# A change to a kernel

A Trainium2 kernel in raw Bass. Each change is traced through the code before it is run; then its result is given, and at the end why.

## The inputs

From the reference program:

~~~python
D_MODEL = 1024
BATCH = 1
SEQ = 1024
DEPTH = 2
PLE_DIM = 256
N_HEADS_DIFF = 4
DIFF_HEAD_DIM = 128
DIFF_HALF = DIFF_HEAD_DIM // 2
N_HEADS_FOX = 4
FOX_HEAD_DIM = 128
DIFF_W = N_HEADS_DIFF * DIFF_HEAD_DIM
FOX_W = N_HEADS_FOX * FOX_HEAD_DIM
MIX_W_EVEN = DIFF_W + FOX_W
EVEN_IN = 3 * DIFF_W + 3 * FOX_W + N_HEADS_FOX
Q_BLOCK = 128
GLA_HEADS = 4
GLA_DK = (D_MODEL // 2) // GLA_HEADS
GLA_DV = D_MODEL // GLA_HEADS
GLA_LOWRANK = 16
GLA_GATE_NORM = 16.0
GLA_CHUNK = 64
MIX_W_ODD = GLA_HEADS * GLA_DV
ODD_IN = 2 * GLA_HEADS * GLA_DK + 2 * GLA_HEADS * GLA_DV + GLA_LOWRANK
D_FF = 4 * D_MODEL
EPS = 1e-6
N_EVEN = (DEPTH + 1) // 2
N_ODD = DEPTH // 2
kernel_name = "hybrid_diff_fox_gla_trunk"
_drawn_inputs = setup_inputs
def setup_inputs(seed: int = 0) -> dict:
    key = jax.random.key(seed)
    ks = jax.random.split(key, 32)
    def nrm(k, shape, scale):
        return jax.random.normal(k, shape, jnp.float32) * scale
    def gain(k, shape):
        return 1.0 + 0.02 * jax.random.normal(k, shape, jnp.float32)
    return {
        "x": nrm(ks[0], (BATCH, SEQ, D_MODEL), 1.0),
        "p": nrm(ks[1], (DEPTH, BATCH, SEQ, PLE_DIM), 1.0),
        "norm_mix": gain(ks[2], (DEPTH, D_MODEL)),
        "norm_mlp": gain(ks[3], (DEPTH, D_MODEL)),
        "norm_ple": gain(ks[4], (DEPTH, D_MODEL)),
        "norm_final": gain(ks[5], (D_MODEL,)),
        "even_w_in": nrm(ks[6], (N_EVEN, D_MODEL, EVEN_IN), D_MODEL ** -0.5),
        "even_b_f": jax.random.uniform(ks[7], (N_EVEN, N_HEADS_FOX), jnp.float32, 1.0, 4.0),
        "lam_q1": nrm(ks[8], (N_EVEN, DIFF_HALF), 0.1),
        "lam_k1": nrm(ks[9], (N_EVEN, DIFF_HALF), 0.1),
        "lam_q2": nrm(ks[10], (N_EVEN, DIFF_HALF), 0.1),
        "lam_k2": nrm(ks[11], (N_EVEN, DIFF_HALF), 0.1),
        "diff_subln": gain(ks[12], (N_EVEN, DIFF_HEAD_DIM)),
        "even_w_o": nrm(ks[13], (N_EVEN, MIX_W_EVEN, D_MODEL), MIX_W_EVEN ** -0.5),
        "odd_w_in": nrm(ks[14], (N_ODD, D_MODEL, ODD_IN), D_MODEL ** -0.5),
        "odd_w_gk": nrm(ks[15], (N_ODD, GLA_LOWRANK, GLA_HEADS * GLA_DK), GLA_LOWRANK ** -0.5),
        "odd_b_gk": nrm(ks[16], (N_ODD, GLA_HEADS * GLA_DK), 0.1),
        "gla_onorm": gain(ks[17], (N_ODD, GLA_DV)),
        "odd_w_o": nrm(ks[18], (N_ODD, MIX_W_ODD, D_MODEL), MIX_W_ODD ** -0.5),
        "w_up": nrm(ks[19], (DEPTH, D_MODEL, D_FF), D_MODEL ** -0.5),
        "w_down": nrm(ks[20], (DEPTH, D_FF, D_MODEL), D_FF ** -0.5),
        "w_ple_gate": nrm(ks[21], (DEPTH, D_MODEL, D_MODEL), D_MODEL ** -0.5),
        "w_ple_proj": nrm(ks[22], (DEPTH, PLE_DIM, D_MODEL), PLE_DIM ** -0.5),
    }
def setup_inputs(seed=0):
    import zlib
    import numpy as np
    out = dict(_drawn_inputs(seed))
    spreads = {}
    factors = {'norm_ple': 49.634,
     'norm_final': 7.282,
     'lam_k1': 8.0,
     'lam_q2': 8.0,
     'diff_subln': 5.114,
     'odd_b_gk': 3.101,
     'gla_onorm': 30.901,
     'norm_mlp': 2.786}
    for name, (base, spread) in spreads.items():
        noise = np.random.default_rng([zlib.crc32(name.encode()), seed]).standard_normal(out[name].shape)
        drawn = base * np.exp(spread * noise) if base else spread * noise
        out[name] = __import__('jax').numpy.asarray(drawn.astype(out[name].dtype))
    for name, factor in factors.items():
        out[name] = (out[name] * factor).astype(out[name].dtype)
    return out
~~~

## The kernel

This version passes the check below. Parts that the changes do not touch are left out, as marked.

~~~python
from contextlib import ExitStack
import concourse.bass as bass
from concourse import mybir
from concourse.alu_op_type import AluOpType as ALU
F32 = mybir.dt.float32
F32R = mybir.dt.float32r
I32 = mybir.dt.int32
ACT = mybir.ActivationFunctionType
AX = mybir.AxisListType.X
ds = bass.ds
P = 128
D = 1024
SEQ = 1024
KT = D // P
HALF = SEQ // 2
NQT = SEQ // P
FF = 4 * D
CHUNKS = FF // D
PLE = 256
HEADS = 8
DIFF_HEADS = 4
GLA_HEADS = 4
DK = 128
DV = 256
LOWRANK = 16
LEVELS = 7
EPS = 1e-6
# ... lines 28 to 31 left out
SUB_LAG = DIFF_HEADS
O_ORDER = [0, 1, 2, 4, 5, 6, 3, 7]
PANELS_MIX = 1 + 3 * HEADS
PANELS_MLP = 2 * KT * CHUNKS
PANELS_LAYER = PANELS_MIX + KT + PANELS_MLP + 4 + KT
PANELS = 2 * PANELS_LAYER
# ... lines 38 to 44 stand in the diff
        assert left >= 0, left
        self.counts = list(counts[:-1]) + [counts[-1] + left]
        self.units = units
    def complete(self, point):
        return sum(self.counts[:point]) // PIECES
    def fresh(self, point):
# ... lines 51 to 62 stand in the diff
    def __add__(self, n):
        if isinstance(n, Idx):
            return Idx(self.c + n.c, self.terms + n.terms)
# ... lines 66 to 74 left out
    def at(self, add=0):
        v = self.c + add
        for k, r in self.terms:
            v = r * k + v
        return v
    def cols(self, n, scale=None, add=0):
        s = self.times(n if scale is None else scale)
        return ds(s.at(add), n)
class Chain:
    def __init__(self, eng, sem):
        self.eng, self.sem, self.base, self.n = eng, sem, Idx(0), 0
    def link(self, ins):
        self.n += 1
        ins.then_inc(self.sem, 1)
        self.eng.wait_ge(self.sem, self.base.at(self.n))
    def enter(self, reg, steps, start=0):
# ... lines 91 to 111 left out
PLAN = [plan_layer(0), plan_layer(1)]
def build_trunk(nc, x_t, p_t, panels, gains, b_f, lam_vec, g_sub, w_gk, b_gk, g_on, out_t):
# ... lines 114 to 116 left out
    with ctx:
# ... lines 118 to 148 left out
        v_t, c_row, q_raw, k_raw, lmask_built = m["v_t"], m["c_row"], m["q_raw"], m["k_raw"], m["lmask_built"]
        o_raw1, dec, lev, att = m["o_raw1"], m["dec"], m["lev"], m["att"]
# ... lines 151 to 165 left out
        rstd = sb("rstd", [P, SEQ])
        sumsq = sb("sumsq", [P, 2, HALF])
        m = overlay([("zt", [P, 2, HALF], F32), ("zs", [P, 2, HALF], F32)],
                    [("cm_hi", [P, SEQ], F32R), ("cm_lo", [P, SEQ], F32R)])
# ... lines 170 to 177 left out
        colc = sb("colc", [P, 64])
        state = sb("state", [P, 2, DV])
# ... lines 180 to 184 left out
        GSUB, BF, BGK, GON = 10, 11, 12, 16
        LAM1, LAM2 = 18, 19
# ... lines 187 to 192 stand in the diff
        to_ps = ctx.enter_context(nc.psum_tensor("to_ps", [P, SEQ], F32))
        w_loaded = [sem("w_loaded0"), sem("w_loaded1")]
# ... lines 195 to 198 left out
        norm_sum, norm_ms, norm_root = sem("norm_sum"), sem("norm_ms"), sem("norm_root")
# ... lines 200 to 211 left out
        sub_sq, sub_sum, sub_ms, sub_root, sub_done = (sem("sub_sq"), sem("sub_sum"), sem("sub_ms"),
                                                       sem("sub_root"), sem("sub_done"))
# ... lines 214 to 225 left out
        on_sq, on_sum, on_ms, on_root = sem("on_sq"), sem("on_sum"), sem("on_ms"), sem("on_root")
# ... lines 227 to 233 left out
        def half_cols(half):
            return slice(half * HALF, (half + 1) * HALF)
# ... lines 236 to 278 left out
        def _(pe):
# ... lines 280 to 283 left out
            def norm_sums(n):
                pe.wait_ge(sq_added, 16 * (n + 1))
                for half in range(2):
                    nc.tensor.matmul(s_ps[:, 0, half_cols(half)], ones[:], sumsq[:, half], start=True,
                                     stop=True).then_inc(norm_sum, 1)
            def unit(p, half, hi, lo, x_base=None, k_order=range(KT), part=None):
                s, u = p.parity, p.times(2) + half
                if not part:
# ... lines 292 to 295 left out
                for n, k in enumerate(k_order):
                    if part is not None and n * PIECES // KT != part:
                        continue
                    if x_base is not None:
# ... lines 300 to 306 stand in the diff
                    unit(p, half, hi, lo, x_base, k_order)
                    if norm is not None and half == 0:
                        norm_sums(norm)
            def filler(share, first):
                done = [0]
                def fill(point):
                    for _ in range(share.counts[point]):
                        u, part = divmod(done[0], PIECES)
                        unit(first + u // 2, u % 2, a_hi, a_lo, part=part)
                        done[0] += 1
                return fill
            def stage(p, count, hi, lo, x_base=None, norm=None, k_order=range(KT)):
                if x_base is not None:
                    for s in range(2):
                        panel(p + s, hi, lo, x_base if s == 0 else None, norm if s == 0 else None,
# ... lines 322 to 326 left out
            def attention(hd, diff, share):
                maps = 2 if diff else 1
                fill = filler(share, hd.times(3) + (PLAN[0]["heads"] + 3))
                def scores(i, mp):
                    keys = (i + 1) * P
                    bank_pair = mp if diff else i % 2
                    r = slice(64 * mp, 64 * mp + 64) if diff else slice(0, P)
                    for c0 in range(0, keys, HALF):
                        c1 = min(keys, c0 + HALF)
                        out = s_ps[:, bank_pair, c0:c1]
                        product(out, q_hi[r, i * P:(i + 1) * P], q_lo[r, i * P:(i + 1) * P],
                                k_hi[r, c0:c1], k_lo[r, c0:c1], True, False)
                        if not diff:
                            for cm in (cm_hi, cm_lo):
                                nc.tensor.matmul(out, negones_r[:], cm[0:DIFF_HEADS, c0:c1], start=False,
# ... lines 342 to 350 stand in the diff
                            pe.wait_ge(tr_lo, hd.times(GROUPS_HEAD).at(done + g))
                        for j in range(4 * g, min(4 * g + 4, i + 1)):
                            last = nc.tensor.transpose(to_ps[:, (j - 4 * g) * P:(j - 4 * g + 1) * P],
                                                       prob[:, 1 if diff else i % 2, j * P:(j + 1) * P], ident[:])
                        last.then_inc(tr_ready, 1)
                def values(c):
                    pe.wait_ge(tr_lo, hd.times(GROUPS_HEAD).at(sum(GROUPS[:2 * c + 2])))
                    pe.wait_ge(o_evacuated, hd.times(4).at(c + 1))
                    for j in range(2 * c + 2):
                        q0 = P if j == 2 * c + 1 else 0
                        last = product(to_ps[:, HALF + q0:HALF + 256], v_hi[:, j], v_lo[:, j],
                                       pt_hi[:, j, q0:256], pt_lo[:, j, q0:256], j == 0, j == 2 * c + 1)
                    last.then_inc(pv_ready, 1)
                pe.wait_ge(qk_lo_ready, hd.times(2).at(2))
                if not diff:
# ... lines 366 to 377 stand in the diff
                            if diff:
                                pe.wait_ge(exp_ready, task(hd, i, mp, diff).at(1))
                            elif i >= 1:
                                pe.wait_ge(exp_ready, task(hd, i - 1, 0, diff).at(1))
# ... lines 382 to 388 stand in the diff
                        pe.wait_ge(sub_sq, hd.at(1 - SUB_LAG))
                        for half in range(2):
# ... lines 391 to 400 stand in the diff
                for half in range(2):
                    last = nc.tensor.matmul(to_ps[:, half_cols(half)], wgk_h[:], gl_t[0:LOWRANK, half_cols(half)],
                                            start=True, stop=True)
                last.then_inc(gk_sum, 1)
            def gla_head(hd, share, first, v_panel, following):
                fill = filler(share, first)
                pe.wait_ge(unit_free, v_panel.times(2).at(2))
                if share.units != 8:
                    pe.wait_ge(on_ms, hd.at())
                for t in range(2):
# ... lines 411 to 416 stand in the diff
                    if lv < LEVELS:
                        pe.wait_ge(lev_ready, hd.times(LEVELS).at(lv + 1))
                    if lv >= 2:
                        pe.wait_ge(lev_done, n.at(lv - 1))
                    for c in range(NQT):
                        cs = slice(c * P, (c + 1) * P)
# ... lines 423 to 436 stand in the diff
                    cs = slice(c * P, (c + 1) * P)
                    if c >= 1:
                        pe.wait_ge(st_ready, hd.times(NQT - 1).at(c))
                    if c < NQT - 1:
                        nc.tensor.matmul(to_ps[:, 0:DV], k_tok[:, cs], v_tok[:, c], start=True,
# ... lines 442 to 444 left out
                    for t in range(2):
                        out = s_ps[:, c % 2, t * P:(t + 1) * P]
                        last = nc.tensor.matmul(out, v_tok[:, c, t * P:(t + 1) * P], att[:, cs], start=True,
                                                stop=(c == 0))
                        if c >= 1:
# ... lines 450 to 466 stand in the diff
                def ff_chunk(c, first):
                    p = c.times(2 * KT) + st["mlp"]
                    if first:
                        stage(p, KT, b_hi, b_lo, Idx(st["x_mlp"]), st["norm"] + 1)
# ... lines 471 to 476 left out
                panel(Idx(st["gate"]), b_hi, b_lo, Idx(st["x_ple"]), st["norm"] + 2)
                for j in range(4):
                    p = st["ple"] + j
                    s = p % 2
# ... lines 481 to 487 stand in the diff
                    for e in range(2):
                        pe.wait_ge(unit_free, 2 * p + e - 1)
                        for b in range(2):
                            for k in range(2):
                                o = k * HALF + (2 * e + b) * P
                                last = product(s_ps[:, e, half_cols(b)], wh[:, o:o + P], wl[:, o:o + P],
                                               a_hi[:, 4 + k, half_cols(half)], a_hi[:, 6 + k, half_cols(half)],
                                               k == 0, k == 1)
                        last.then_inc(unit_ready, 1)
# ... lines 497 to 501 left out
            panel(Idx(st["mix"]), a_hi, a_lo, Idx(st["x_mix"]), st["norm"])
# ... lines 503 to 527 left out
        def _(gp):
            steps = Chain(gp, g_step)
            gp.dma_start(gcol[:], gains).then_inc(const_loaded, 16)
            gp.dma_start(colc[:, GSUB:GSUB + 1], g_sub).then_inc(const_loaded, 16)
            gp.dma_start(colc[0:DIFF_HEADS, BF:BF + 1], b_f).then_inc(const_loaded, 16)
            gp.dma_start(colc[:, BGK:BGK + GLA_HEADS], b_gk).then_inc(const_loaded, 16)
            gp.dma_start(colc[:, GON:GON + 2], g_on).then_inc(const_loaded, 16)
# ... lines 535 to 546 left out
            def tile_squares(n, o, first):
                for half in range(2):
                    a = add_squares(n, o, half)
                    if first:
                        if n >= 1:
                            gp.wait_ge(norm_sum, 2 * n)
                        nc.gpsimd.tensor_copy(sumsq[:, half], zs[:, half]).then_inc(sq_added, 1)
                    else:
                        gp.wait_ge(sq_added, a.at(-1))
                        nc.gpsimd.tensor_tensor(sumsq[:, half], sumsq[:, half], zs[:, half],
                                                ALU.add).then_inc(sq_added, 1)
# ... lines 558 to 579 left out
            steps.link(nc.gpsimd.tensor_copy(lmask_built[:, LEVELS], ident[:]))
            gp.dma_start(m_dram, lmask_built[:].rearrange("p a n -> p (a n)")).then_inc(masks_stored, 16)
            for layer, st in enumerate(PLAN):
# ... lines 583 to 587 left out
                all_squares(st["norm"] + 1)
                all_squares(st["norm"] + 2)
# ... lines 590 to 594 left out
                                 h[:, o.cols(1)].rearrange("p a n -> p (a n)")).then_inc(h_spilled, 16)
                all_squares(st["norm"] + 3, spill if layer == 0 else None)
        @block.scalar
# ... lines 598 to 603 stand in the diff
                act.wait_ge(w_loaded[p.parity], p.half().times(16).at(16))
                if not (isinstance(p.at(), int) and p.at() < 2):
                    act.wait_ge(unit_ready, p.times(2).at(-2))
                A(whi[:, p.parity], wraw[:, p.parity], ACT.Copy).then_inc(w_hi_ready, 1)
            def finish(n, o, half, next_hi):
                a = o.times(2) + (16 * n + half)
                src = h[:, o.cols(1), half_cols(half)].rearrange("p a n -> p (a n)")
                if not (isinstance(a.at(), int) and a.at() < 2):
                    act.wait_ge(sq_added, a.at(-1))
                A(zs[:, half], src, ACT.Square).then_inc(sq_ready, 1)
                if next_hi is not None:
# ... lines 615 to 622 stand in the diff
                    for u in range(taken[0], share.complete(point)):
                        work(first + u // 2, u)
                        taken[0] += 1
                return take
            def split_qk(hd):
                act.wait_ge(unit_free, hd.times(6).at(6))
                A(q_hi[:], q_raw[:], ACT.Copy).then_inc(qk_hi_ready, 1)
                A(k_hi[:], k_raw[:], ACT.Copy).then_inc(qk_hi_ready, 1)
            def split_gates(hd):
                A(cm_hi[0:DIFF_HEADS], c_row[0:DIFF_HEADS], ACT.Copy,
                  scale=ident[0:DIFF_HEADS, hd.cols(1, add=-DIFF_HEADS)]).then_inc(cm_hi_ready, 1)
            def split_o(src, o):
                for half in range(2):
                    A(a_hi[:, o.cols(1), half_cols(half)].rearrange("p a n -> p (a n)"),
                      src[:, o.cols(1), half_cols(half)].rearrange("p a n -> p (a n)"),
                      ACT.Copy).then_inc(x_hi_ready, 1)
            def attention(hd, diff, share, following):
                maps = 2 if diff else 1
                last_head = share is NO_SHARE
# ... lines 642 to 644 left out
                take = taker(share, hd.times(3) + (PLAN[0]["heads"] + 3), next_weights)
                def exps(i, mp):
                    n = (i + 1) * P
                    act.wait_ge(negmax_ready, task(hd, i, mp, diff).at(1))
                    pair = mp if diff else i % 2
                    c = 2 * (i % 2) + mp
                    A(prob[:, pair, 0:n], s_ps[:, pair, 0:n], ACT.Exp, bias=colc[:, NEG + c:NEG + c + 1],
                      accum_out=colc[:, L + c:L + c + 1]).then_inc(exp_ready, 1)
                for mp in range(maps):
                    exps(0, mp)
                act.wait_ge(vt_ready, hd.at(1))
                A(v_hi[:].rearrange("p a n -> p (a n)"), to_ps[:], ACT.Copy).then_inc(v_hi_ready, 1)
                if not diff:
                    A(v_t[:], o_raw[:, hd.cols(1, scale=1, add=-SUB_LAG)].rearrange("p a n -> p (a n)"),
# ... lines 659 to 661 left out
                done = 0
                for i in range(NQT):
                    if diff:
                        n, c = (i + 1) * P, C2 + 2 * (i % 2) + 1
                        act.wait_ge(coef_ready, hd.times(NQT).at(i + 1))
                        A(prob[:, 1, 0:n], prob[:, 1, 0:n], ACT.Copy, scale=colc[:, c:c + 1]).then_inc(scaled_ready, 1)
                    if i + 1 < NQT:
# ... lines 669 to 678 stand in the diff
                            split_gates(hd + 1)
                    if i % 2 == 0 and i >= 2:
                        act.wait_ge(pv_ready, hd.times(4).at(i // 2))
                    for g in range(GROUPS[i]):
                        n = min(4, i + 1 - 4 * g)
                        act.wait_ge(tr_ready, hd.times(GROUPS_HEAD).at(done + 1))
                        A(pt_hi[:, 4 * g:4 * g + n, (i % 2) * P:(i % 2 + 1) * P],
                          to_ps[:, 0:n * P].rearrange("p (j q) -> p j q", q=P), ACT.Copy).then_inc(tr_hi, 1)
                        done += 1
                    if diff and i + 1 < NQT:
# ... lines 689 to 693 left out
                take(len(share.counts))
# ... lines 695 to 704 left out
            def output_gate(p):
                for half in range(2):
                    act.wait_ge(unit_free, p.times(2).at(half + 1))
                    A(zs[:, half], zt[:, half], ACT.Sigmoid).then_inc(sig_ready, 1)
            def gla_head(hd, share, first, following):
# ... lines 710 to 714 left out
                take = taker(share, first, unit_work)
                act.wait_ge(vtok_sum, hd.at(1))
                for t in range(2):
                    last = A(v_tok[:, :, t * P:(t + 1) * P], s_ps[:, t].rearrange("p (c n) -> p c n", n=P), ACT.Copy)
                last.then_inc(vtok_ready, 1)
                for e in range(LEVELS + 2):
                    act.wait_ge(dec_in, hd.times(LEVELS + 2).at(e + 1))
                    if e == LEVELS:
                        A(dec[:], b_cum[:], ACT.Exp)
                        A(colc[:, EB:EB + NQT], b_cum[:, P - 1:SEQ:P], ACT.Exp).then_inc(dec_exp, 1)
# ... lines 725 to 744 stand in the diff
                    for s in range(2):
                        body(Idx(s, [(2, i)]))
            def rest_of_layer(layer):
# ... lines 748 to 752 left out
                def wo(o):
                    for half in range(2):
                        act.wait_ge(unit_free, (o + st["wo"]).times(2).at(half + 1))
                        finish(st["norm"] + 1, o, half, b_hi)
                    w_hi(o + (st["wo"] + 2))
                pairs(KT, wo)
                norm_root_of(st["norm"] + 1)
# ... lines 760 to 780 left out
                def sigmoid(p, o, half):
                    act.wait_ge(unit_free, p.times(2).at(half + 1))
                    act.wait_ge(sq_added, (o.times(2) + (16 * (st["norm"] + 3) + half)).at(-1))
                    A(zs[:, half], zt[:, half], ACT.Sigmoid).then_inc(sig_ready, 1)
# ... lines 785 to 794 left out
                A(a_hi[:, 4:6], p_raw[:], ACT.Copy).then_inc(p_hi_ready, 1)
# ... lines 796 to 815 left out
            A(negones_r[:], ones[0:DIFF_HEADS], ACT.Copy, scale=-1.0).then_inc(ph_ready, 1)
            A(colc[:, LAM1:LAM1 + 2], colc[:, LAM1:LAM1 + 2], ACT.Exp).then_inc(lam_exp, 1)
# ... lines 818 to 853 left out
        def _(dve):
# ... lines 855 to 862 left out
            def tile_of(t, o, half):
                return t[:, o.cols(1), half_cols(half)].rearrange("p a n -> p (a n)")
            def split_lo(n, o, half, x, hi, lo):
                dve.wait_ge(x_hi_ready, x.at(1))
# ... lines 867 to 876 stand in the diff
                p = hd.times(3) + (PLAN[0]["heads"] + u // 2)
                half = u % 2
                dve.wait_ge(unit_ready, p.times(2).at(half + 1))
                dst = (q_raw, k_raw, v_t)[u // 2][:, half_cols(half)]
                if u < 2:
                    V.scalar_tensor_tensor(dst, bank(half), colc[:, hd.cols(1, add=QS)],
                                           rstd[:, half_cols(half)], ALU.mult, ALU.mult).then_inc(unit_free, 1)
                else:
                    V.tensor_tensor(dst, bank(half), rstd[:, half_cols(half)], ALU.mult).then_inc(unit_free, 1)
# ... lines 886 to 891 left out
            def split_gates(hd):
                dve.wait_ge(cm_hi_ready, hd.at(1 - DIFF_HEADS))
                V.scalar_tensor_tensor(cm_lo[0:DIFF_HEADS], c_row[0:DIFF_HEADS],
                                       ident[0:DIFF_HEADS, hd.cols(1, add=-DIFF_HEADS)],
                                       cm_hi[0:DIFF_HEADS], ALU.mult, ALU.subtract).then_inc(cm_lo_ready, 1)
# ... lines 897 to 901 left out
            def taker(share, work):
                taken = [0]
                def take(point):
                    for u in range(taken[0], share.complete(point)):
                        work(u)
                        taken[0] += 1
                return take
            def attention(hd, diff, share, following):
                maps = 2 if diff else 1
                last_head = share is NO_SHARE
                take = taker(share, lambda u: evacuate_raw(hd + 1, u))
                x_o = Idx(PLAN[0]["x_o"] // 2)
                def negmax(i, mp):
                    n = (i + 1) * P
                    dve.wait_ge(scores_ready, task(hd, i, mp, diff).at(1))
# ... lines 917 to 919 left out
                def evacuate(c):
                    dve.wait_ge(pv_ready, hd.times(4).at(c + 1))
                    V.tensor_copy(o_raw[:, hd.cols(1), c * 256:(c + 1) * 256].rearrange("p a n -> p (a n)"),
                                  to_ps[:, HALF:HALF + 256]).then_inc(o_evacuated, 1)
# ... lines 924 to 928 left out
                done = 0
                for i in range(NQT):
                    n, c = (i + 1) * P, 2 * (i % 2)
                    dve.wait_ge(exp_ready, task(hd, i, maps - 1, diff).at(1))
                    steps.link(V.reciprocal(colc[:, RL + c:RL + c + maps], colc[:, L + c:L + c + maps]))
                    if diff:
                        V.tensor_tensor(colc[:, C2 + c:C2 + c + 2], colc[:, RL + c:RL + c + 2],
                                        colc[:, ONE:ONE + 2], ALU.mult).then_inc(coef_ready, 1)
                    else:
                        V.tensor_scalar(prob[:, i % 2, 0:n], prob[:, i % 2, 0:n], colc[:, RL + c:RL + c + 1], None,
                                        ALU.mult).then_inc(w_ready, 1)
                    if i + 1 < NQT:
                        negmax(i + 1, 0)
                    if diff:
                        dve.wait_ge(coef_ready, hd.times(NQT).at(i + 1))
                        dve.wait_ge(scaled_ready, hd.times(NQT).at(i + 1))
                        V.scalar_tensor_tensor(prob[:, 1, 0:n], prob[:, 0, 0:n], colc[:, C2 + c:C2 + c + 1],
# ... lines 946 to 952 stand in the diff
                            split_gates(hd + 1)
                    if i % 2 == 0 and i >= 2:
                        evacuate(i // 2 - 1)
                    for g in range(GROUPS[i]):
                        n = min(4, i + 1 - 4 * g)
                        done += 1
                        dve.wait_ge(tr_hi, hd.times(GROUPS_HEAD).at(done))
                        q = slice((i % 2) * P, (i % 2 + 1) * P)
# ... lines 961 to 975 stand in the diff
                    if last_head and i < KT - 1:
                        if O_ORDER[i] == DIFF_HEADS - 1:
# ... lines 978 to 980 left out
                take(len(share.counts))
# ... lines 982 to 984 left out
            def log_sigmoid(x, t, scale):
                steps.link(V.scalar_tensor_tensor(t, x, 0.0, t, ALU.min, ALU.subtract))
                if scale != 1.0:
                    steps.link(V.tensor_scalar(t, t, scale, None, ALU.mult))
            def gk_cumulate(hd):
                dve.wait_ge(gk_log, hd.at(1))
                log_sigmoid(b_cum[:], q_dec[:], 1.0 / 16.0)
                steps.link(V.tensor_tensor_scan(b_cum[:], resets[:], q_dec[:], 0.0, ALU.mult, ALU.add))
            def gk_start(hd):
                dve.wait_ge(gk_sum, hd.at(1))
                V.tensor_scalar(b_cum[:], to_ps[:], colc[:, hd.cols(1, add=BGK)], None, ALU.add).then_inc(gk_in, 1)
            def evacuate_vqk(p, u):
# ... lines 997 to 999 left out
                if u // 2 == 2:
                    V.scalar_tensor_tensor(dst, bank(half), DK ** -0.5, rstd[:, half_cols(half)], ALU.mult,
                                           ALU.mult).then_inc(unit_free, 1)
                else:
                    V.tensor_tensor(dst, bank(half), rstd[:, half_cols(half)], ALU.mult).then_inc(unit_free, 1)
                if half:
                    w_lo(p + 2)
            def evacuate_gate(hd, p, u):
                t, half = u // 2, u % 2
                dve.wait_ge(unit_ready, p.times(2).at(half + 1))
                V.tensor_tensor(zt[:, half], bank(half), rstd[:, half_cols(half)], ALU.mult).then_inc(unit_free, 1)
# ... lines 1011 to 1018 left out
            def gla_head(hd, share, first, following):
# ... lines 1020 to 1026 left out
                take = taker(share, unit_work)
# ... lines 1028 to 1036 left out
                def level(lv):
                    hb = 64 >> lv
                    dve.wait_ge(dec_exp, hd.times(LEVELS + 2).at(lv + 1))
                    if lv >= 1:
                        dve.wait_ge(lev_sum, hd.times(LEVELS + 1).at(lv))
                    d, t, kk, qq = (a[:].rearrange("p (b n) -> p b n", n=2 * hb) for a in (dec, lev, k_t, q_t))
                    V.tensor_tensor(t[:, :, 0:hb], d[:, :, 0:hb], kk[:, :, 0:hb], ALU.mult)
                    V.tensor_tensor(t[:, :, hb:2 * hb], d[:, :, hb:2 * hb], qq[:, :, hb:2 * hb],
                                    ALU.mult).then_inc(lev_ready, 1)
                    dve.wait_ge(lev_ready, hd.times(LEVELS).at(lv + 1))
                def place(lv):
                    dve.wait_ge(lev_sum, hd.times(LEVELS + 1).at(lv + 1))
                    if lv >= 1:
                        dve.wait_ge(lev_done, hd.times(LEVELS + 1).at(lv))
                    V.memset(colc[:, MARK + 2 + lv:MARK + 3 + lv], 0.0)
                    mask = lmask[:, lv:lv + 1].bitcast(I32).to_broadcast([P, NQT, P])
                    V.copy_predicated(att[:].rearrange("p (c n) -> p c n", n=P), mask,
                                      s_ps[:, lv % 2].rearrange("p (c n) -> p c n", n=P)).then_inc(lev_done, 1)
                decays(0)
                for lv in range(LEVELS):
                    level(lv)
                    if lv + 1 < LEVELS:
                        decays(lv + 1)
                    else:
# ... lines 1061 to 1067 stand in the diff
                b = b_cum[:].rearrange("p (c n) -> p c n", n=P)
                V.tensor_tensor(dec[:].rearrange("p (c n) -> p c n", n=P),
                                b[:, :, P - 1:P].to_broadcast([P, NQT, P]), b, ALU.subtract).then_inc(dec_in, 1)
                dve.wait_ge(dec_exp, hd.times(LEVELS + 2).at(LEVELS + 2))
                V.tensor_tensor(k_dec[:], k_t[:], dec[:], ALU.mult).then_inc(ktok_in, 1)
# ... lines 1073 to 1079 stand in the diff
                            V.tensor_copy(state_c(0), to_ps[:, 0:DV]).then_inc(st_ready, 1)
                        else:
                            V.scalar_tensor_tensor(state_c(c), state_c(c - 1), colc[:, EB + c:EB + c + 1],
                                                   to_ps[:, 0:DV], ALU.mult, ALU.add).then_inc(st_ready, 1)
                        dve.wait_ge(st_ready, hd.times(NQT - 1).at(c + 1))
# ... lines 1085 to 1098 stand in the diff
                steps.link(last)
                take(len(share.counts))
            def pairs(count, body, links=0):
                with dve.Fori(0, count // 2) as i:
                    steps.enter(i, links)
                    for s in range(2):
                        body(Idx(s, [(2, i)]))
                    steps.leave(count // 2, links)
            def rest_of_layer(layer):
                st = PLAN[layer]
                if layer == 1:
                    V.memset(colc[:, MARK:MARK + 1], 0.0).then_inc(o_gated, 1)
                    pairs(KT, lambda o: split_o(o_raw1, o + st["x_o"] // 2, o))
                def wo(o):
                    for half in range(2):
# ... lines 1114 to 1117 left out
                        V.tensor_tensor(tile_of(h, o, half), bank(half), tile_of(h, o, half),
                                        ALU.add).then_inc(unit_free, 1)
# ... lines 1120 to 1123 left out
                def ff_chunk(c, last_chunk):
                    p = c.times(2 * KT) + st["mlp"]
                    x = c.times(16) + st["x_hid"]
                    def up(o):
                        for half in range(2):
                            dve.wait_ge(unit_ready, (p + o).times(2).at(half + 1))
                            V.scalar_tensor_tensor(zt[:, half], bank(half), 0.0, rstd[:, half_cols(half)], ALU.max,
                                                   ALU.mult).then_inc(unit_free, 1)
# ... lines 1132 to 1135 left out
                    def down(o):
                        for half in range(2):
                            dve.wait_ge(unit_ready, (p + (o + KT)).times(2).at(half + 1))
                            V.tensor_tensor(tile_of(h, o, half), bank(half), tile_of(h, o, half),
                                            ALU.add).then_inc(unit_free, 1)
# ... lines 1141 to 1150 left out
                def gate_in(p, half):
                    dve.wait_ge(unit_ready, p.times(2).at(half + 1))
                    V.tensor_tensor(zt[:, half], bank(half), rstd[:, half_cols(half)], ALU.mult).then_inc(unit_free, 1)
                def gate_out(o, half):
# ... lines 1155 to 1157 left out
                    V.tensor_tensor(tile_of(h, o, half), tile_of(h, o, half), zt[:, half], ALU.add).then_inc(h_ready, 1)
# ... lines 1159 to 1176 left out
                for j in range(4):
                    for e in range(2):
                        o = 4 * (j % 2) + 2 * e
                        dve.wait_ge(unit_ready, 2 * (st["ple"] + j) + e + 1)
                        V.tensor_copy(pp[:, o:o + 2, half_cols(j // 2)],
                                      s_ps[:, e].rearrange("p (a n) -> p a n", n=HALF)).then_inc(unit_free, 1)
# ... lines 1183 to 1194 left out
                    gate(Idx(o))
                next_lo(Idx(KT - 1), 1)
# ... lines 1197 to 1202 stand in the diff
                steps.link(V.tensor_tensor(zt[:, 1, t * 64:(t + 1) * 64], lam_in[:, 2 * t * 64:(2 * t + 1) * 64],
                                           lam_in[:, (2 * t + 1) * 64:(2 * t + 2) * 64], ALU.mult))
            V.tensor_reduce(colc[:, LAM1:LAM1 + 2], zt[:, 1, 0:128].rearrange("p (t n) -> p t n", t=2), AX,
                            ALU.add).then_inc(const_ready, 1)
# ... lines 1207 to 1211 left out
            steps.link(V.tensor_tensor(colc[:, NEGLAM:NEGLAM + 1], colc[:, LAM2:LAM2 + 1], colc[:, LAM1:LAM1 + 1],
                                       ALU.subtract))
            steps.link(V.tensor_scalar(colc[:, NEGLAM:NEGLAM + 1], colc[:, NEGLAM:NEGLAM + 1], LAM_INIT, None,
                                       ALU.subtract))
            steps.link(V.tensor_scalar(colc[:, GSUB:GSUB + 1], colc[:, GSUB:GSUB + 1], 1.0 - LAM_INIT, None, ALU.mult))
# ... lines 1217 to 1219 left out
            for half in range(2):
                dve.wait_ge(unit_ready, half + 1)
                V.tensor_tensor(prob[0:F, 0, half_cols(half)], bank(half, F), rstd[0:F, half_cols(half)],
                                ALU.mult).then_inc(unit_free, 1)
# ... lines 1224 to 1227 left out
            V.tensor_scalar(prob[0:F, 0], prob[0:F, 0], colc[0:F, BF:BF + 1], None, ALU.add).then_inc(fl_ready, 1)
# ... lines 1229 to 1233 left out
            with dve.Fori(0, DIFF_HEADS // 2) as i:
                links = 2 * NQT
# ... lines 1236 to 1245 left out
            norm_scale(st["norm"])
            for half in range(2):
                dve.wait_ge(unit_ready, 2 * st["mix"] + half + 1)
                V.tensor_tensor(gl_t[0:LOWRANK, half_cols(half)], bank(half, LOWRANK), rstd[0:LOWRANK, half_cols(half)],
                                ALU.mult).then_inc(unit_free, 1)
# ... lines 1251 to 1253 left out
            steps.link(V.memset(resets[:], 1.0))
            steps.link(V.memset(resets[:, 0:SEQ:P], 0.0))
# ... lines 1256 to 1260 left out
                evacuate_vqk(p + u // 2, u)
            dve.wait_ge(masks_loaded, 16)
# ... lines 1263 to 1269 stand in the diff
            gla_head(Idx(3), GLA_SHARE[4], p + 20, False)
            for u in range(4):
# ... lines 1272 to 1274 left out
            for o in range(KT):
                V.scalar_tensor_tensor(h[:, o], h[:, o], gcol[:, 6 * KT + o:6 * KT + o + 1], rstd[:], ALU.mult,
                                       ALU.mult).then_inc(final_ready, 1)
def kernel(**inputs):
# ... lines 1279 to 1281 left out
    a = {k: np.asarray(v) for k, v in inputs.items()}
# ... lines 1283 to 1299 left out
    for hd in range(HEADS):
# ... lines 1301 to 1335 left out
~~~

## The check

Each version is built for the chip and then run in the instruction-level simulator with its race detector on. The run must end, and the outputs must be finite and agree with the reference within bounds. A version can fail by a data race, a semaphore race, a deadlock, NaN or inf, wrong values, a read of memory that it has not written, or a refusal by the build. The simulator fills memory that was never written with NaN and refuses most reads of bytes that still belong to an earlier tile.

## Change 1, to the kernel above

~~~diff
--- before.py
+++ after.py
@@ -38,7 +38,7 @@
 UNITS = 2 * KT
 GROUPS = [1 if i < 4 else 2 for i in range(NQT)]
 GROUPS_HEAD = sum(GROUPS)
-PIECES = 4
+PIECES = 8
 class Share:
     def __init__(self, counts, units):
         left = PIECES * units - sum(counts)
@@ -51,12 +51,12 @@
         return range(self.complete(point - 1) if point else 0, self.complete(point))
     def rest(self):
         return range(self.complete(len(self.counts) - 1), self.units)
-ATT_SHARE = Share([1] + [1, 0, 1] * 4 + [1, 1, 1] * 3 + [2, 2, 2], 6)
-NO_SHARE = Share([0] * 25, 0)
+ATT_SHARE = Share([2, 2] + [1, 1, 0, 2] * 4 + [2, 1, 3, 1] * 3 + [1, 0, 3, 3], 6)
+NO_SHARE = Share([0] * 34, 0)
 GLA_EVACUATIONS = (0, 3, 5, 7)
 GLA_SHARE = {n: Share(c, n) for n, c in {
-    8: [2] * 8 + [2, 2] + [1] * 8 + [2, 2], 12: [2] * 8 + [4, 4] + [2] * 8 + [4, 4],
-    4: [1] * 8 + [1, 1] + [0] * 8 + [3, 3]}.items()}
+    8: [4] + [3] * 8 + [4, 4] + [1] * 8 + [10, 10], 12: [8] + [4] * 8 + [6, 6] + [3] * 8 + [10, 10],
+    4: [4] + [2] * 8 + [4, 4] + [0] * 8 + [2, 2]}.items()}
 class Idx:
     def __init__(self, c, terms=()):
         self.c, self.terms = c, tuple(terms)
@@ -187,6 +187,7 @@
         NEG, L, RL = 20, 24, 28
         C2 = 32
         EB = 40
+        EPSC = 60
         MARK = 50
         gemm_ps = ctx.enter_context(nc.psum_tensor("gemm_ps", [P, 2, HALF], F32))
         s_ps = ctx.enter_context(nc.psum_tensor("s_ps", [P, 2, SEQ], F32))
@@ -300,7 +301,7 @@
                         pe.wait_ge(x_lo_ready, x_base.at(2 * n + half + 1))
                     last = product(gemm_ps[:, half], whi[:, s, k], wlo[:, s, k],
                                    hi[:, k, half_cols(half)], lo[:, k, half_cols(half)], n == 0, n == KT - 1)
-                if part is None or part == PIECES - 1:
+                if part in (None, PIECES - 1):
                     last.then_inc(unit_ready, 1)
             def panel(p, hi, lo, x_base=None, norm=None, k_order=range(KT)):
                 for half in range(2):
@@ -342,9 +343,11 @@
                                                  stop=False, skip_group_check=True)
                     nc.tensor.matmul(s_ps[:, bank_pair, i * P:keys], ident_r[:], mask_r[:], start=False,
                                      stop=True, skip_group_check=True).then_inc(scores_ready, 1)
-                def transposes(i, done):
+                def transposes(i, done, between):
                     pe.wait_ge(w_ready, hd.times(NQT).at(i + 1))
                     for g in range(GROUPS[i]):
+                        if g == 1:
+                            between()
                         if i == 0:
                             pe.wait_ge(v_lo_ready, hd.at(1))
                         else:
@@ -366,12 +369,13 @@
                     pe.wait_ge(cm_lo_ready, hd.at(1 - DIFF_HEADS))
                 for mp in range(maps):
                     scores(0, mp)
+                fill(0)
                 pe.wait_ge(unit_free, hd.times(6).at(8))
                 pe.wait_ge(o_evacuated, hd.times(4).at(1))
                 for t in range(NQT):
                     last = nc.tensor.transpose(to_ps[:, t * P:(t + 1) * P], v_t[:, t * P:(t + 1) * P], ident[:])
                 last.then_inc(vt_ready, 1)
-                fill(0)
+                fill(1)
                 for i in range(NQT):
                     for mp in range(2):
                         if i + 1 < NQT and mp < maps:
@@ -382,7 +386,7 @@
                             if not diff and i == 3:
                                 pe.wait_ge(sub_ms, hd.at(1 - SUB_LAG))
                             scores(i + 1, mp)
-                        fill(3 * i + mp + 1)
+                        fill(4 * i + mp + 2)
                     if i >= 2 and i % 2 == 0:
                         values(i // 2 - 1)
                     if not diff and i == 1:
@@ -391,10 +395,8 @@
                             last = nc.tensor.matmul(s_ps[:, half, HALF:SEQ], ones[:], v_t[:, half_cols(half)],
                                                     start=True, stop=True)
                         last.then_inc(sub_sum, 1)
-                    transposes(i, sum(GROUPS[:i]))
-                    if i + 1 < NQT:
-                        fill(3 * i + 3)
-                fill(3 * NQT)
+                    transposes(i, sum(GROUPS[:i]), lambda: fill(4 * i + 4))
+                    fill(4 * i + 5)
                 values(3)
             def gk_sums(hd):
                 pe.wait_ge(gk_w, hd.at(1))
@@ -411,6 +413,7 @@
                     for c in range(NQT):
                         last = nc.tensor.transpose(s_ps[:, t, c * P:(c + 1) * P], vg_t[:, t, c * P:(c + 1) * P], ident[:])
                 last.then_inc(vtok_sum, 1)
+                fill(0)
                 pe.wait_ge(vtok_ready, hd.at(1))
                 for lv in range(LEVELS + 1):
                     n = hd.times(LEVELS + 1)
@@ -423,14 +426,14 @@
                         kk, qq = (lev, lev) if lv < LEVELS else (k_t, q_t)
                         last = nc.tensor.matmul(s_ps[:, lv % 2, cs], kk[:, cs], qq[:, cs], start=True, stop=True)
                     last.then_inc(lev_sum, 1)
-                    fill(lv)
-                fill(8)
+                    fill(1 + lv)
+                fill(9)
                 pe.wait_ge(ktok_in, hd.at(1))
                 for c in range(NQT):
                     cs = slice(c * P, (c + 1) * P)
                     last = nc.tensor.transpose(to_ps[:, cs], k_dec[:, cs], ident[:])
                 last.then_inc(ktok_sum, 1)
-                fill(9)
+                fill(10)
                 pe.wait_ge(ktok_ready, hd.at(1))
                 pe.wait_ge(lev_done, hd.times(LEVELS + 1).at(LEVELS + 1))
                 for c in range(NQT):
@@ -450,17 +453,17 @@
                             last = nc.tensor.matmul(out, state_c(c - 1)[:, t * P:(t + 1) * P], q_dec[:, cs],
                                                     start=False, stop=True)
                     last.then_inc(gla_o, 1)
-                    fill(10 + c)
+                    fill(11 + c)
                 if following:
                     gk_sums(hd + 1)
-                fill(18)
+                fill(19)
                 pe.wait_ge(on_sq, hd.at(1))
                 for half in range(2):
                     for t, sq in enumerate((dec, lev)):
                         last = nc.tensor.matmul(s_ps[:, 0, half_cols(half)], ones[:], sq[:, half_cols(half)],
                                                 start=(t == 0), stop=(t == 1))
                 last.then_inc(on_sum, 1)
-                fill(19)
+                fill(20)
             def rest_of_layer(layer):
                 st = PLAN[layer]
                 stage(Idx(st["wo"]), KT, a_hi, a_lo, Idx(st["x_o"]), k_order=O_ORDER if layer == 0 else range(KT))
@@ -481,7 +484,7 @@
                     pe.wait_ge(w_lo_ready, p + 1)
                     if j == 0:
                         pe.wait_ge(p_lo_ready, layer + 1)
-                        pe.wait_ge(norm_ms, st["norm"] + 3)
+                        pe.wait_ge(norm_ms, 2 * (st["norm"] + 3))
                     half = j // 2
                     wh = whi[:, s].rearrange("p k m -> p (k m)")
                     wl = wlo[:, s].rearrange("p k m -> p (k m)")
@@ -598,6 +601,7 @@
         def _(act):
             steps = Chain(act, a_step)
             A = nc.scalar.activation
+            eps = colc[:, EPSC:EPSC + 1]
             def w_hi(p):
                 if p.at() is not None and isinstance(p.at(), int) and p.at() >= PANELS:
                     return
@@ -615,8 +619,14 @@
                     A(next_hi[:, o.cols(1), half_cols(half)].rearrange("p a n -> p (a n)"), src, ACT.Copy,
                       scale=gcol[:, o.cols(1, add=KT * n)]).then_inc(x_hi_ready, 1)
             def norm_root_of(n):
-                act.wait_ge(norm_ms, n + 1)
-                A(rstd[:], rstd[:], ACT.Sqrt).then_inc(norm_root, 1)
+                for half in range(2):
+                    act.wait_ge(norm_sum, 2 * n + half + 1)
+                    r = rstd[:, half_cols(half)]
+                    A(r, s_ps[:, 0, half_cols(half)], ACT.Ln, scale=1.0 / D, bias=eps).then_inc(norm_ms, 1)
+                for half in range(2):
+                    act.wait_ge(norm_ms, 2 * n + half + 1)
+                    r = rstd[:, half_cols(half)]
+                    A(r, r, ACT.Exp, scale=-0.5).then_inc(norm_root, 1)
             def taker(share, first, work):
                 taken = [0]
                 def take(point):
@@ -669,10 +679,13 @@
                         if diff:
                             act.wait_ge(w_ready, hd.times(NQT).at(i + 1))
                         exps(i + 1, 0)
-                    take(3 * i + 1)
+                    take(4 * i + 2)
                     if i == 2 and not diff:
+                        act.wait_ge(sub_sum, hd.at(1 - SUB_LAG))
+                        A(v_t[:].rearrange("p (t n) -> p t n", t=2), s_ps[:, :, HALF:SEQ], ACT.Ln, scale=1.0 / P,
+                          bias=eps).then_inc(sub_ms, 1)
                         act.wait_ge(sub_ms, hd.at(1 - SUB_LAG))
-                        A(v_t[:], v_t[:], ACT.Sqrt).then_inc(sub_root, 1)
+                        A(v_t[:], v_t[:], ACT.Exp, scale=-0.5).then_inc(sub_root, 1)
                     if i + 1 == NQT and following:
                         split_qk(hd + 1)
                         if not diff:
@@ -725,20 +738,24 @@
                     else:
                         A(dec[:], dec[:], ACT.Exp).then_inc(dec_exp, 1)
                     if e < LEVELS:
-                        take(e)
+                        take(1 + e)
                 act.wait_ge(ktok_sum, hd.at(1))
                 A(k_tok[:], to_ps[:], ACT.Copy).then_inc(ktok_ready, 1)
                 for c in range(NQT):
                     if c in GLA_EVACUATIONS:
-                        take(9 + c)
+                        take(10 + c)
+                take(19)
                 act.wait_ge(gla_o_free, hd.times(NQT).at(NQT))
                 for t, dst in enumerate((dec, lev)):
                     last = A(dst[:], o_raw1[:, (hd.times(2) + t).cols(1)].rearrange("p a n -> p (a n)"), ACT.Square)
                 last.then_inc(on_sq, 1)
                 if following:
                     gk_logs(hd + 1)
+                take(20)
+                act.wait_ge(on_sum, hd.at(1))
+                A(dec[:], s_ps[:, 0], ACT.Ln, scale=1.0 / DV, bias=eps).then_inc(on_ms, 1)
                 act.wait_ge(on_ms, hd.at(1))
-                A(dec[:], dec[:], ACT.Sqrt).then_inc(on_root, 1)
+                A(dec[:], dec[:], ACT.Exp, scale=-0.5).then_inc(on_root, 1)
                 take(len(share.counts))
             def pairs(count, body):
                 with act.Fori(0, count // 2) as i:
@@ -867,10 +884,7 @@
                 V.scalar_tensor_tensor(tile_of(lo, o, half), tile_of(h, o, half), gcol[:, o.cols(1, add=KT * n)],
                                        tile_of(hi, o, half), ALU.mult, ALU.subtract).then_inc(x_lo_ready, 1)
             def norm_scale(n):
-                dve.wait_ge(norm_sum, 2 * n + 2)
-                V.tensor_scalar(rstd[:], s_ps[:, 0], 1.0 / D, EPS, ALU.mult, ALU.add).then_inc(norm_ms, 1)
-                dve.wait_ge(norm_root, n + 1)
-                steps.link(V.reciprocal(rstd[:], rstd[:]))
+                dve.wait_ge(norm_root, 2 * n + 2)
             def bank(half, rows=P):
                 return gemm_ps[0:rows, half]
             def evacuate_raw(hd, u):
@@ -946,7 +960,7 @@
                                                prob[:, 1, 0:n], ALU.mult, ALU.add).then_inc(w_ready, 1)
                         if i + 1 < NQT:
                             negmax(i + 1, 1)
-                    take(3 * i + 1)
+                    take(4 * i + 2)
                     if i + 1 == NQT and following:
                         split_qk(hd + 1)
                         if not diff:
@@ -961,15 +975,8 @@
                         V.tensor_tensor(pt_lo[:, 4 * g:4 * g + n, q],
                                         to_ps[:, 0:n * P].rearrange("p (j q) -> p j q", q=P),
                                         pt_hi[:, 4 * g:4 * g + n, q], ALU.subtract).then_inc(tr_lo, 1)
-                    if not diff and i == 1:
-                        dve.wait_ge(sub_sum, hd.at(1 - SUB_LAG))
-                        for half in range(2):
-                            last = V.tensor_scalar(v_t[:, half_cols(half)], s_ps[:, half, HALF:SEQ], 1.0 / P, EPS,
-                                                   ALU.mult, ALU.add)
-                        last.then_inc(sub_ms, 1)
                     if not diff and i == 3:
                         dve.wait_ge(sub_root, hd.at(1 - SUB_LAG))
-                        steps.link(V.reciprocal(v_t[:], v_t[:]))
                         o = o_raw[:, hd.cols(1, add=-SUB_LAG)].rearrange("p a n -> p (a n)")
                         V.scalar_tensor_tensor(o, o, colc[:, GSUB:GSUB + 1], v_t[:], ALU.mult,
                                                ALU.mult).then_inc(sub_done, 1)
@@ -1061,7 +1068,7 @@
                         V.memset(colc[:, MARK + 1:MARK + 2], 0.0).then_inc(dec_in, 1)
                     if lv >= 1:
                         place(lv - 1)
-                    take(lv)
+                    take(1 + lv)
                 place(LEVELS - 1)
                 dve.wait_ge(dec_exp, hd.times(LEVELS + 2).at(LEVELS + 1))
                 steps.link(V.tensor_tensor(q_dec[:], q_t[:], dec[:], ALU.mult))
@@ -1073,7 +1080,7 @@
                 place(LEVELS)
                 for c in range(NQT):
                     if c in GLA_EVACUATIONS:
-                        take(9 + c)
+                        take(10 + c)
                     if c < NQT - 1:
                         dve.wait_ge(st_sum, hd.times(NQT - 1).at(c + 1))
                         if c == 0:
@@ -1085,14 +1092,13 @@
                     dve.wait_ge(gla_o, hd.times(NQT).at(c + 1))
                     V.tensor_copy(o_raw1[:, hd.times(2).cols(2, scale=1), c * P:(c + 1) * P],
                                   s_ps[:, c % 2, 0:DV].rearrange("p (t n) -> p t n", n=P)).then_inc(gla_o_free, 1)
+                take(19)
                 if following:
                     gk_start(hd + 1)
-                dve.wait_ge(on_sum, hd.at(1))
-                V.tensor_scalar(dec[:], s_ps[:, 0], 1.0 / DV, EPS, ALU.mult, ALU.add).then_inc(on_ms, 1)
+                take(20)
                 if following:
                     gk_cumulate(hd + 1)
                 dve.wait_ge(on_root, hd.at(1))
-                steps.link(V.reciprocal(dec[:], dec[:]))
                 for t in range(2):
                     o = o_raw1[:, (hd.times(2) + t).cols(1)].rearrange("p a n -> p (a n)")
                     last = V.tensor_tensor(o, o, dec[:], ALU.mult)
@@ -1197,6 +1203,7 @@
             V.memset(ones[:], 1.0).then_inc(const_ready, 1)
             V.memset(colc[:, QS:QS + DIFF_HEADS], 64 ** -0.5).then_inc(o_evacuated, 1)
             V.memset(colc[:, QS + DIFF_HEADS:QS + HEADS], 128 ** -0.5)
+            V.memset(colc[:, EPSC:EPSC + 1], EPS)
             steps.link(V.memset(colc[:, ONE:ONE + 1], 1.0))
             dve.wait_ge(const_loaded, 16 * 7)
             for t in range(2):
@@ -1263,7 +1270,7 @@
             gla_head(Idx(0), GLA_SHARE[8], p + 4, True)
             with dve.Fori(1, GLA_HEADS - 1) as i:
                 hd = Idx(0, [(1, i)])
-                links = 2 + 1 + 1 + 1 + 1 + 8
+                links = 2 + 1 + 1 + 1 + 8
                 steps.enter(i, links, 1)
                 gla_head(hd, GLA_SHARE[12], hd.times(6) + (st["heads"] + 2), True)
                 steps.leave(GLA_HEADS - 2, links)
~~~

### Trace

**Step 1. The hunks in order.**
- `PIECES` goes from 4 to 8. `ATT_SHARE` becomes a 34-point list, `NO_SHARE` 34 zeros, and `GLA_SHARE` 21-point lists. These decide when pieces of `gemm_ps` units are issued.
- `EPSC = 60` is a new column of `colc` ([P, 64]).
- `unit` tests `part in (None, PIECES - 1)`.
- `transposes` takes `between`, called at g == 1. Attention fills move to 0, 1, 4i+2 to 4i+5.
- `gla_head` on PE: fills run 0, 1+lv, 9, 10, 11+c, 19, 20.
- The PLE wait becomes `2 * (st["norm"] + 3)` on `norm_ms`.
- On ACT, rsqrt becomes Ln then Exp for `rstd` (per half), `v_t` and GLA's `dec`. Takes are renumbered.
- On DVE, `tensor_scalar` and `reciprocal` go from norm, sub-norm and GLA norm. Takes are renumbered, a memset of `EPSC` is added, and links drop by one.

**Step 2. List sums.** Attention: 4 + 4·4 + 3·7 + 7 = 48 = 8·6, length 2+16+12+4 = 34; the highest index is 4·7+5 = 33. `between` runs only where GROUPS is 2 (i ≥ 4), so indices 4, 8, 12 and 16 are never called; each holds 0. GLA 8: 4+24+8+8+20 = 64. GLA 12: 8+32+12+24+20 = 96. GLA 4: 4+16+8+0+4 = 32. No piece is lost, and `left` is 0 everywhere.

**Step 3. Column 60.** NEG to C2 ends at 35, EB covers 40 to 47. `place(7)` writes MARK+9 = 59, so 60 is clear of those. QS and ONE have their definitions left out. The memset stands before `steps.link(V.memset(colc[:, ONE:ONE + 1], 1.0))` and the later `const_ready` of the lambda reduce. ACT's own wait lines there are left out; its Exp on LAM1 follows that reduce.

**Step 4. Does ACT overwrite `rstd` under DVE readers?** Norm n+1 needs squares of the new `h`. ACT squares after `unit_free` of the DVE adds, which follow DVE's reads of the old `rstd` in its strict FIFO queue. Ordered. The two Ln calls read separate 2 KiB banks of `s_ps[:, 0]`, each after its own `norm_sum`. `norm_ms` and `norm_root` reach 2n+2, matching DVE's wait and PLE's 2·(st+3). Ln and Exp are legal ACT functions with a [P,1] bias.

**Step 5. Sub-norm.** PE writes banks `s_ps[:, half, HALF:SEQ]` at i = 1; ACT reads both at i = 2 after `sub_sum`, then increments `sub_ms`. PE's `scores(4)` at i = 3 waits on `sub_ms`. DVE waits on `sub_root` before using `v_t`. This closes. Whether a fox loop counts its removed link is in left-out lines.

**Step 6. GLA norm.** ACT overwrites `dec` only after `on_sum`, hence after PE read it. The next head's `s_ps` write waits on `on_ms`. `gk_cumulate` now runs without DVE's `on_sum` wait, but writes only `q_dec` and `b_cum`; DVE has waited for all eight `gla_o`, so PE's reads of `q_dec` are over. One `reciprocal` link left the loop, and `links` falls from 14 to 13.

**Step 7. Attention: can a unit start before its bank is freed?** `gemm_ps` has two halves, so unit u reuses the half of unit u−2. The printed PLE form is `pe.wait_ge(unit_free, 2 * p + e - 1)`, which is u−1 units freed; `unit`'s own line under `if not part:` is left out, but `u` is formed there for it.
Unit 4 starts at piece 32. Before i = 5 there are 27 pieces; fill(22) makes 29, fill(23) 30, fill(24) 33, so it starts between the transpose groups. DVE's take(22) at i = 5 gives 27//8 = 3, freeing units 0 to 2 before its transpose loop. Unit 5 starts in fill(29); take(26) gives 34//8 = 4, freeing unit 3. Units 2 and 3 have their predecessors freed at i = 1 and i = 3. No cycle.

**Step 8. GLA share 12, the levels.** Cumulative pieces after fills 0 to 8 are 8, 12, 16, 20, 24, 28, 32, 36, 40. DVE's take(1) to take(7) give 1, 1, 2, 2, 3, 3, 4 units. Unit 4 starts in fill(7) and needs unit 2, freed at take(5). Unit 5 starts at piece 40 in fill(9) (to 46) and needs unit 3, freed at take(7), whose pieces are done in fill(6). Unit 6 starts at piece 48 in fill(10) (46 to 52) and needs unit 4. DVE's take(10) at c = 0 comes before its `st_sum` wait, and 46//8 = 5 frees units 0 to 4. Fine so far.

**Step 9. GLA share 12, the chunk loop.** fill(11) at c = 0 issues pieces 52, 53, 54. fill(12) at c = 1 issues 55, 56, 57. Piece 56 is part 0 of unit 7, which needs unit 5 out of half 1.
When does DVE free unit 5? take(10) stops at unit 4, since unit 5 ends at piece 47 and only 46 are counted. `GLA_EVACUATIONS = (0, 3, 5, 7)`, so the next take is take(13) at c = 3 (58//8 = 7).
To get there DVE must pass c = 2: `dve.wait_ge(st_sum, hd.times(NQT - 1).at(c + 1))` needs the third state product, and `dve.wait_ge(gla_o, hd.times(NQT).at(c + 1))` the third output. PE issues both at c = 2, after `fill(11 + c)` of c = 1. PE waits inside fill(12) for DVE, and DVE waits at c = 2 for PE.

**Step 10. Does another path free unit 5?** The only takes shown in DVE's chunk loop are those at 0, 3, 5 and 7; take(19) is after the loop. ACT does not increment `unit_free` in any printed line. For comparison, the old list counted 24 pieces after fill(9), 26 after fill(10), 28 after fill(11), so unit 7 began at piece 28 in fill(12), then c = 2. PE's third `st_sum` and `gla_o` preceded it, and DVE could reach c = 3. The new list moved that start one chunk earlier without moving the take.

**Step 11. The other two lists.** Share 8: unit 5 starts at piece 40, in fill(15), and needs unit 3, freed at take(10) (32//8 = 4). Unit 6 starts at piece 48 in fill(19) and needs unit 4, freed at c = 5 by take(15) = 5. Unit 7 starts at piece 56 in fill(20) and needs unit 5: take(19) gives 44//8 = 5 and take(20) 54//8 = 6, and the latter precedes DVE's `on_root` wait. Share 4: unit 3 starts in fill(10), and unit 1 is freed at take(7). Both run, so head 0 of the GLA layer passes.

**Step 12. Weighing.** Numbers, banks and new operands hold in the printed lines. The cycle of step 9 is independent of timing: GLA head 1, the first with share 12, should stop with PE at unit 7's `unit_free` wait and DVE at the third `st_sum`. It rests on the left-out wait in `unit` being u−1, which the PLE line and two banks support. Forecast: a deadlock.

Verdict before the run: it deadlocks (chance of passing: 7 in 100).

### Result

The version deadlocked.

~~~text
DeadlockException: Deadlock detected!
simulate(): machine quiescent with 42 timeline(s) still parked — deadlock:
  core 0 I-12458: parked on SemWait { wait: SyncWait { sync_type: semaphore, id: 183, ant_name: Some("st_sum"), wait_mode: sem_ge_reg, wait_value: None, wait_reg: Some("DVE_tmp_12231") }, receive_overhead_ns: 7 }
  core 0 I-13578: parked on SemWait { wait: SyncWait { sync_type: semaphore, id: 103, ant_name: Some("w_lo_ready"), wait_mode: sem_ge_reg, wait_value: None, wait_reg: Some("SP_tmp_181") }, receive_overhead_ns: 0 }
  core 0 I-5401: parked on SemWait { wait: SyncWait { sync_type: semaphore, id: 105, ant_name: Some("unit_free"), wait_mode: sem_ge_reg, wait_value: None, wait_reg: Some("PE_tmp_5398") }, receive_overhead_ns: 29 }
[cut]
~~~

## Trying a fix

Step 9 found this. I-5401, `unit_free` with PE_tmp_5398, fits PE at unit 7; I-12458, semaphore 183 `st_sum` with DVE_tmp_12231, fits DVE at c = 2. I-13578 is SP, likely downstream. The message is cut. Unit 5 needs a take before c = 2's waits.

~~~diff
--- before.py
+++ after.py
@@ -54,5 +54,5 @@
 ATT_SHARE = Share([2, 2] + [1, 1, 0, 2] * 4 + [2, 1, 3, 1] * 3 + [1, 0, 3, 3], 6)
 NO_SHARE = Share([0] * 34, 0)
-GLA_EVACUATIONS = (0, 3, 5, 7)
+GLA_EVACUATIONS = (0, 2, 5, 7)
 GLA_SHARE = {n: Share(c, n) for n, c in {
     8: [4] + [3] * 8 + [4, 4] + [1] * 8 + [10, 10], 12: [8] + [4] * 8 + [6, 6] + [3] * 8 + [10, 10],
~~~

At c = 2 `take(12)` counts 55//8 = 6 and frees unit 5 before the third `st_sum`. Unit 8 then starts in fill(15) and needs unit 6, freed by `take(15)` at c = 5, whose predecessors PE has issued. Unit 9 needs unit 7, freed there too. Shares 8 and 4 gain no unit from the moved point. No link count changes. Left-out evacuation lines and a later fault behind the deadlock remain the risk. Chance of passing: 86 in 100.

The patched version passed the check.

The pass confirms that an evacuation point at c = 2 ends the deadlock and that nothing printed or left out fails behind it in the simulator; the patched version was not run on a chip. The patch cures the fault and keeps the whole change. It gives up share 12's take at c = 3: unit 6, which `take(13)` was to free there, now waits for `take(15)` at c = 5. Shares 8 and 4 evacuate as before.

## Why change 1 failed

The deciding rule comes from the code: a fill that opens a unit may wait for a bank only if the take that frees it lies before every DVE wait on work that PE issues after that fill. Before the change unit 7 also began in `fill(12)`, but as `fill(10 + c)` that was c = 2, after that chunk's products. A chip would hang too: the Trainium skill's page "Debugging Trainium Hangs" lists unsatisfiable semaphore waits as a cause.

The trace in hindsight. The forecast was right, by the real cause. Steps 9 and 10 decided it, and the recounts of steps 2, 7, 8 and 11 hold. One step is imprecise: step 4 says "ACT squares after `unit_free` of the DVE adds", but the PLE gate's add ends in `.then_inc(h_ready, 1)`, so that case was not covered by the named line.

Steps 7 to 9 rest on the left-out wait in `unit`, taken from the PLE line; PE parked on `unit_free` supports it. The doubts of steps 3 and 5, about `EPSC` and the fox loop's link count, are settled in the simulator by the patched version, which leaves those lines alone.

To carry over. When work pieces are redistributed between fill points on one engine, recompute for each list the fill at which every unit starts, and check that the other engine's take freeing that unit's bank needs nothing the first engine issues after that fill.
